# A change to a kernel

A Trainium2 kernel in raw Bass. Each change is traced through the code before it is run; then its result is given, and at the end why.

## The inputs

From the reference program:

~~~python
D_MODEL = 1024
BATCH = 1
SEQ = 1024
DEPTH = 1
CHUNK = 64
N_MIXERS = 3
N_HEADS = 16
HEAD_DIM = D_MODEL // N_HEADS
Q_BLOCK = 128
SG_CHUNK = 128
SG_WIDTH = D_MODEL
SG_GROUPS = 8
SG_GROUP_DIM = SG_WIDTH // SG_GROUPS
CONV_WIDTH = 31
D_FF = 4 * D_MODEL
N_A = (DEPTH + 2) // N_MIXERS
N_B = (DEPTH + 1) // N_MIXERS
N_C = DEPTH // N_MIXERS
EPS = 1e-6
D_MIX = D_MODEL
D_POOL = D_MIX // 4
POOL_WINDOWS = (2, 4, 8, 16)
N_POOL_GROUPS = len(POOL_WINDOWS)
POOL_GROUP = D_POOL // N_POOL_GROUPS
D_RWKV = D_MIX - D_POOL
HEAD_SIZE = 64
N_RWKV_HEADS = D_RWKV // HEAD_SIZE
D_DECAY_LORA = 64
D_AAA_LORA = 64
D_GATE_LORA = 128
D_RWKV_IN = 3 * D_RWKV + D_DECAY_LORA + D_AAA_LORA + D_GATE_LORA
D_IN = D_POOL + D_RWKV_IN
N_GROUPS = 4
EXPERTS_PER_GROUP = 8
N_EXPERTS = N_GROUPS * EXPERTS_PER_GROUP
TOP_K = 2
D_EXPERT = D_MODEL // 4
ROW_BLOCK = 128
LN_EPS = 1e-5
LNX_EPS = 64e-5
DEEPNORM_ALPHA = (2.0 * DEPTH) ** 0.25
DEEPNORM_BETA = (8.0 * DEPTH) ** -0.25
def setup_inputs(seed=0):
    out = dict(first_inputs(seed))
    for name, value in second_inputs(seed + 1).items():
        if name != "x":
            out[name + "_2"] = value
    return out
def setup_inputs(seed=0):
    import zlib
    import numpy as np
    out = dict(_drawn_inputs(seed))
    spreads = {}
    factors = {'norm_mix': 4.219,
     'fox_q_norm': 5.695,
     'fox_k_norm': 6.257,
     'a0_2': 4.622,
     'k_k_2': 23.644,
     'k_a_2': 3.193,
     'lnx_b_2': 28.92,
     'ln1_b_2': 3.768,
     'router_group_b_2': 4.998,
     'router_expert_b_2': 7.635,
     'ln2_b_2': 5.52,
     'w_up_2': 4.148,
     'lnx_g_2': 3.401}
    for name, (base, spread) in spreads.items():
        noise = np.random.default_rng([zlib.crc32(name.encode()), seed]).standard_normal(out[name].shape)
        drawn = base * np.exp(spread * noise) if base else spread * noise
        out[name] = __import__('jax').numpy.asarray(drawn.astype(out[name].dtype))
    for name, factor in factors.items():
        out[name] = (out[name] * factor).astype(out[name].dtype)
    return out
~~~

## The kernel

This version passes the check below. Parts that the changes do not touch are left out, as marked.

~~~python
from contextlib import ExitStack
import concourse.bass as bass
from concourse import mybir
F32 = mybir.dt.float32
BF16 = mybir.dt.bfloat16
I32 = mybir.dt.int32
U32 = mybir.dt.uint32
ALU = mybir.AluOpType
ACT = mybir.ActivationFunctionType
AX = mybir.AxisListType
P = 128
S = 1024
# ... lines 13 to 16 left out
HEADS = 16
# ... lines 18 to 32 left out
    def ps(self, name, shape, dt=F32):
        return self.stack.enter_context(self.nc.psum_tensor(f"{self.tag}_{name}", shape, dt))
    def sem(self, name):
        handle = self.stack.enter_context(self.nc.semaphore(f"{self.tag}_{name}"))
        USED.append(handle)
        return handle
# ... lines 39 to 80 left out
        last = nc.tensor.matmul(pmod[:, m:m + 1], lhsT=acc[m // KT][:, (m % KT) * P:(m % KT + 1) * P],
                                rhs=ones[:, 0:1], start=True, stop=True)
# ... lines 83 to 106 left out
def stage_norm_qkv(nc, x, cols1, w_ada, w_f, b_f, w_qkv, qk_gain, main, xres, modc, cols, silu, hT, wf, fb, ss, f_rows, gates, norm, gain, ident):
# ... lines 108 to 120 left out
    with Scope(nc, "qkv") as s:
# ... lines 122 to 124 left out
        ps = s.ps("ps", [P, 8, NB])
# ... lines 126 to 167 left out
        with nc.Block() as block:
# ... lines 169 to 280 left out
            def _(act):
# ... lines 282 to 289 left out
                def first(c, i):
# ... lines 291 to 294 left out
                    nc.scalar.copy(first_copy, ps[:, bank_of[c, i, "m1"], 0:HN]).then_inc(taken, 1)
# ... lines 296 to 321 left out
                for r in range(0, 2 * KT, 2):
                    act.wait_ge(turned, r + 1)
                    nc.scalar.copy(hT[:, r % KT, (r // KT) * NB:(r // KT + 1) * NB], ps[:, r % TB, :]).then_inc(taken_a, 1)
                act.wait_ge(mm_mod, 1)
                nc.scalar.copy(mod_rows, ps[:, mod_bank, :]).then_inc(rows_taken, 1)
# ... lines 327 to 333 left out
                nc.scalar.copy(fparts, ps[:, 6:8, :].rearrange("p a b -> p (a b)")).then_inc(f_copied, 1)
# ... lines 335 to 349 left out
            def _(dve):
# ... lines 351 to 370 left out
                def block_of(c, i, name):
# ... lines 372 to 452 left out
                tt(silu_wide, work[:, 0, :].unsqueeze(2).to_broadcast([P, KT, GW]),
                   cols[:, 0:KT].unsqueeze(2).to_broadcast([P, KT, GW]), ALU.mult).then_inc(silu_st, 1)
# ... lines 455 to 522 left out
        self.at = {}
    def add(self, *key):
        self.at[key] = len(self.at)
    def __getitem__(self, key):
        return self.at[key]
def attention_turns():
    first = Turns()
# ... lines 530 to 549 left out
def stage_attention(nc, x, xres, qkv, norm, gain, tail, f_rows, w_ada, w_o, silu, ada_acc, ident, ident16, future16):
    first = attention_turns()
    with Scope(nc, "att") as s:
# ... lines 553 to 578 left out
        with nc.Block() as block:
# ... lines 580 to 603 left out
            def _(pe):
# ... lines 605 to 613 left out
                def scores(g):
                    p, i = g // TT, tile_of(g)
                    if g % TT == 0:
                        pe.wait_ge(left[0], first["qk", p, 3] + 1)
# ... lines 618 to 645 left out
                def with_v(g):
# ... lines 647 to 650 left out
                    for j in range(i + 1):
                        if j % 4 == 0:
                            pe.wait_ge(left[0], first["p", g, j // 4] + 1)
# ... lines 654 to 659 left out
                def turn_r(p, half):
                    pe.wait_ge(spread, 2 * p + half + 1)
                    pe.wait_ge(left[0], first["r", p, half])
# ... lines 663 to 687 left out
            def _(dve):
                def row_max(g, c):
# ... lines 690 to 694 left out
                    for h in range(2):
                        dve.wait_ge(scored[h], m + 1)
                        if g >= 2:
                            dve.wait_ge(turned[h], (first["p", g - 2, c], part_at(g - 2, c))[h] + 1)
# ... lines 699 to 714 left out
                def out_rows(p, half):
                    dve.wait_ge(left[0], first["r", p, half] + 1)
# ... lines 717 to 755 left out
            def _(act):
                def take_qk(p, r):
                    act.wait_ge(turned[0], first["qk", p, r] + 1)
                    dst = qkv[:, 4 * (r % 2):4 * (r % 2) + 4, cols(r // 2, p)]
                    src = turn[:, 0, :].rearrange("p (a b) -> p a b", b=P)
                    if r < 2:
                        nc.scalar.copy(dst, src).then_inc(left[0], 1)
                    else:
                        nc.scalar.activation(dst, src, ACT.Identity, scale=gain[:, 2:3]).then_inc(left[0], 1)
                def take_p(g, c):
                    w = min(NB, (tile_of(g) + 1) * P - c * NB)
                    act.wait_ge(turned[0], first["p", g, c] + 1)
                    if g >= 2:
                        act.wait_ge(ov, g - 1)
                    nc.scalar.copy(probT[g % 2][:, 0, c * NB:c * NB + w], turn[:, 0, 0:w]).then_inc(left[0], 1)
                def take_r(p, half):
                    act.wait_ge(turned[0], first["r", p, half] + 1)
                    if p or half:
                        act.wait_ge(o_left, o_lefts(p, 0) if half else o_lefts(p - 1, 1))
                    nc.scalar.copy(rT, turn[:, 0, :]).then_inc(left[0], 1)
# ... lines 776 to 803 left out
            def _(pool):
                def stage(p):
                    for w in range(2):
                        heads = slice(w * HEADS + 2 * p, w * HEADS + 2 * p + 2)
# ... lines 808 to 810 left out
                def widen(p, half):
                    pool.wait_ge(inverted, 2 * p + half + 1)
                    if p:
                        pool.wait_ge(turned[0], first["r", p - 1, half] + 1)
                    nc.gpsimd.tensor_copy(rwide[:, half, :, :].rearrange("p n (h d) -> p n h d", d=HD),
                                          rinv[:, p % 2, half, :, :].unsqueeze(3).to_broadcast([P, 4, 2, HD])).then_inc(spread, 1)
# ... lines 817 to 824 left out
QB = NB // 2
# ... lines 826 to 866 left out
def stage_out_mlp(nc, main, tail, early, w1, w2, w_head, xres, ada_acc, b_ada, cols, modc, gates, ones, ident):
# ... lines 868 to 872 left out
    with Scope(nc, "mlp") as s:
# ... lines 874 to 878 left out
        ps = s.ps("ps", [P, 8, NB])
# ... lines 880 to 943 left out
        with nc.Block() as block:
# ... lines 945 to 985 left out
            def _(pe):
# ... lines 987 to 1040 left out
                def up_pair(half, j):
                    n = half * FPAIRS + j
                    b1, b2 = half * NB, half * NB + QB
# ... lines 1044 to 1051 left out
                    product(n, j, "m1", raw(0, 0), token(0, b1))
# ... lines 1053 to 1057 left out
                    product(n, j, "m7", sum_of(2), token(0, b2))
                    product(n, j, "m2", raw(0, HK), token(HK, b1))
                    pe.wait_ge(tokens, 4 * half + 4)
                    product(n, j, "m4", raw(1, HK), lambda k: T4[:, k, :])
                    product(n, j, "m3", sum_of(3), token(HK, b2))
# ... lines 1063 to 1134 left out
            def _(act):
# ... lines 1136 to 1169 left out
                for half in range(2):
                    for j in range(FPAIRS):
# ... lines 1172 to 1175 left out
                        nc.scalar.copy(first_copy, ps[:, bank(n, "m1"), 0:QB]).then_inc(taken, 1)
# ... lines 1177 to 1181 left out
                    for g in range(2 * half, 2 * half + 2):
                        if g == 2:
                            for c in range(KT):
                                act.wait_ge(x_turned, c + 1)
                                nc.scalar.copy(hT[:, c, NB:2 * NB], ps[:, 7, :]).then_inc(x_taken, 1)
                        for i in range(7):
                            act.wait_ge(whole, 7 * g + i + 1)
                            nc.scalar.copy(copies[g][:, i, :], ps[:, i, :]).then_inc(copied, 1)
# ... lines 1190 to 1354 left out
HS = 64
NPAR = 10
MU_R, MU_K, MU_V, W0, A0, K_K, K_A, R_K, LNX_G, LNX_B = range(NPAR)
WIN = 64
WPAIRS = S // P // 2
LEVELS = 6
# ... lines 1361 to 1364 left out
class Steps:
    def __init__(self, sem, names):
        self.sem, self.names = sem, names.split()
    def at(self, i, name):
        return i * len(self.names) + self.names.index(name) + 1
class Early:
    def __init__(self, scope, par_all):
# ... lines 1372 to 1375 left out
        self.cst = scope.sb("cst", [P, 4 + LEVELS + 1, WIN])
        self.head_of = scope.sb("head_of", [P, 2])
        self.keep = scope.sb("keep", [P, 2 * P])
def stage_pool(nc, main, tail, early, head_cols, pool_w, inv_count, lora_in, gate, xres, y_dram, ident, pre, A):
    PAD = 16
    LORA, POOLED = (3, 2), (1, 0)
    GROUP_ORDER = LORA + POOLED
    with Scope(nc, "pool") as s:
# ... lines 1384 to 1387 left out
        ps = s.ps("ps", [P, 8, NB])
        ws = early.rearrange("p (n k c) -> p n k c", n=4, k=KT)
        xT = main[:, :, 2 * D:3 * D]
        copies = tail.rearrange("p (m c) -> p m c", c=NB)
# ... lines 1392 to 1401 left out
        with nc.Block() as block:
# ... lines 1403 to 1456 left out
            def _(act):
                def take(half, n):
                    act.wait_ge(mm, place(half, n) + 1)
                    nc.scalar.copy(z[:, n, PAD + half * NB:PAD + (half + 1) * NB], ps[:, place(half, n), :]).then_inc(copied, 1)
# ... lines 1461 to 1467 left out
                for c in range(KT):
                    act.wait_ge(x_turned, c + 1)
                    nc.scalar.copy(xT[:, c, 0:NB], ps[:, 4 + c % 4, :]).then_inc(x_taken, 1)
# ... lines 1471 to 1475 left out
                nc.scalar.activation(lora_in[0:HS, 0, :], lora_in[0:HS, 0, :], ACT.Tanh).then_inc(bent, 1)
# ... lines 1477 to 1485 left out
            def _(dve):
# ... lines 1487 to 1498 left out
                def pool_sums(half, n):
# ... lines 1500 to 1502 left out
                    for level in range(2 + 2 * n):
                        lo = start + (2 * lag - 1) * half
                        last = level == 1 + 2 * n
                        if last:
                            done(nc.vector.tensor_tensor(dst[HS:P, lo:hi], src[HS:P, lo:hi], src[HS:P, lo - lag:hi - lag], ALU.add))
                            done(nc.vector.tensor_copy(dst[0:HS, lo:hi], src[0:HS, lo:hi]))
                        else:
                            done(nc.vector.tensor_tensor(dst[:, lo:hi], src[:, lo:hi], src[:, lo - lag:hi - lag], ALU.add))
                            src, dst, lag = dst, acc[:, (level + 1) % 2, :], 2 * lag
                    first = PAD if half == 0 else 0
# ... lines 1513 to 1515 left out
                    lo = half * NB + first
# ... lines 1517 to 1533 left out
def stage_rwkv(nc, ps, main, tail, early, pre, w_rkv, lora_up, ln_rows, lora_in, w_mix, ident):
    UT = 2 * P
    UNITS = PAIRS * WPAIRS
    NW = UT // WIN
    HALVES = P // WIN
    MID = WIN // 2 - 1
    TOP = LEVELS - 1
    with Scope(nc, "rwkv") as s:
# ... lines 1542 to 1547 left out
        level = [cst[:, 4 + n, :] for n in range(LEVELS)]
        same_place = cst[:, 4 + LEVELS, :]
# ... lines 1550 to 1560 left out
        bon = s.sb("bon", [P, 2, 2])
# ... lines 1562 to 1564 left out
        GM = tail[:, 1536:2560].rearrange("p (h w n c) -> p h w n c", h=2, w=2, n=4)
        TI = tail[:, 0:256].rearrange("p (u c) -> p u c", u=4)
        TX = tail[:, 256:512].rearrange("p (u c) -> p u c", u=4)
        XS = tail[:, 512:768].rearrange("p (u c) -> p u c", u=4)
        AW = tail[:, 2560:3072].rearrange("p (u a c) -> p u a c", u=4, a=2)
        GH = tail[:, 3072:3584].rearrange("p (u a c) -> p u a c", u=4, a=2)
        QT = s.sb("QT", [P, NW, WIN])
        ZT = s.sb("ZT", [P, NW, HS])
        ST = s.sb("ST", [P, NW, HS])
        STF = s.sb("STF", [P, HS])
        Y = s.sb("Y", [P, 2, 2, HS])
        YN = s.sb("YN", [P, 2, 2, HS])
        BV = s.sb("BV", [P, 2, 2, HS])
# ... lines 1578 to 1586 left out
        pe_l = Steps(s.sem("pe_lora"), "w a")
        pe_a = Steps(s.sem("pe_make"), "g k kk_sum r v gram")
        act_a = Steps(s.sem("act_make"), "w a k g kk_sq ep en ex fac r v")
        dve_a = Steps(s.sem("dve_make"), "par half one_ka lw scan lm lx ends fac ends_on k_d k kk ag k_a rk_of sq_max n2 "
                      "r_z r_d r sakk A B K v_z v_d v R carry fac_in")
# ... lines 1592 to 1600 stand in the diff
        act_y = Steps(s.sem("act_norm"), "y_root n0 n1 n2 n3")
        dve_y = Steps(s.sem("dve_norm"), "s0 s1 s2 s3 a0 a1 a2 a3 y_eps y_inv y_nb y_out")
        pool_y = Steps(s.sem("pool_norm"), "y_g y_bv")
        pool_a = Steps(s.sem("pool_make"), "rk")
        def units():
            return [(2 * h + w, w, h) for h in range(2) for w in range(2)]
        def rows(e):
            return slice(e * WIN, (e + 1) * WIN)
        def heads(h):
# ... lines 1610 to 1615 stand in the diff
            if not (isinstance(unit, int) and unit < 0):
                eng.wait_ge(steps.sem, steps.at(unit, name))
        def each_unit(eng, body, around_last=None):
# ... lines 1619 to 1626 left out
        with nc.Block() as block:
# ... lines 1628 to 1644 left out
            def _(pe):
                A_BANK, B_BANK = 6, 7
                def body(q, col, new_pair, prev, win, nxt):
# ... lines 1648 to 1664 left out
                    def project(n, halves):
# ... lines 1666 to 1668 left out
                        if 0 in halves:
                            if new_pair:
                                pe.wait_ge(w_in[n], 16 * new_pair)
                            if n == 0:
                                wait(pe, act_a, u, "a")
# ... lines 1674 to 1680 stand in the diff
                                last = nc.tensor.matmul(ps[heads(m), banks[half], 0:UT], lhsT=ws[heads(half), n, k, heads(m)],
                                                        rhs=columns(k, heads(half)), start=(k == 0), stop=(k == KT - 1))
                        if 2 * KT - 1 in halves:
                            last.then_inc(pe_a.sem, 1)
                    def gram(w):
                        for n in range(2):
                            at = (2 * w + n) * 2 * WIN
                            for i, h, e in quarters(w):
                                last = nc.tensor.matmul(ps[rows(e), 2 + h, at:at + 2 * WIN].rearrange("p (a b) -> p a b", a=2),
                                                        lhsT=KB[heads(h), w, 1 - n, rows(e)],
                                                        rhs=AR[heads(h), u % 2, :, w * P + e * WIN:w * P + (e + 1) * WIN],
                                                        start=True, stop=True)
                        return last
                    if win:
# ... lines 1695 to 1699 left out
                        last.then_inc(pe_w.sem, 1)
                        wait(pe, dve_w, y, "st3")
# ... lines 1702 to 1705 left out
                        last.then_inc(pe_w.sem, 1)
                    if nxt:
# ... lines 1708 to 1713 left out
                        wait(pe, act_w, y, "y1")
                        nc.tensor.matmul(ps[:, B_BANK, UT:2 * UT], lhsT=up[:, 2, :], rhs=lora_in[:, 1, bass.ds(col, UT)],
                                         start=True, stop=True).then_inc(pe_a.sem, 1)
                        project_keys()
# ... lines 1718 to 1725 stand in the diff
                        if l == 1:
                            project(0, range(0, 4))
                        if l == 2:
                            if nxt:
                                wait(pe, act_a, u, "kk_sq")
                                wait(pe, dve_w, q, "bon")
# ... lines 1732 to 1741 left out
                        if l == 5:
                            if prev:
                                if nxt:
                                    wait(pe, dve_a, u, "n2")
                                elif win:
                                    wait(pe, dve_w, q, "bon")
# ... lines 1748 to 1759 left out
                            project(2, range(1, 4))
                        if l == 4:
                            project(2, range(8, 11))
# ... lines 1763 to 1785 stand in the diff
                    if not win:
                        if nxt:
                            wait(pe, dve_a, u, "R")
# ... lines 1789 to 1792 left out
                    wait(pe, dve_w, q, f"tx{TOP}")
                    wait(pe, act_w, q, "aw1")
                    if prev:
# ... lines 1796 to 1806 stand in the diff
                    def e_out(h, w, e):
                        return ps[heads(h), (4 if w == 0 else 0) + e, 0:HS]
                    def y_from_v(w):
                        for i, h, e in quarters(w):
                            nc.tensor.matmul(y_out(h, w, e), lhsT=GM[rows(e), h, w, 3, :], rhs=tm[rows(e), w, 2, heads(h)],
                                             start=True, stop=False)
                    def y_from_h(w):
                        for i, h, e in quarters(w):
# ... lines 1815 to 1824 stand in the diff
                        return last
                    def e_state(n):
                        for h in range(2):
                            last = nc.tensor.matmul(e_out(h, n // HALVES, n % HALVES), lhsT=ZT[heads(h), n, :], rhs=ST[heads(h), n, :],
                                                    start=False, stop=True)
                        last.then_inc(pe_w.sem, 1)
                    def y_state(n):
                        for h in range(2):
                            last = nc.tensor.matmul(y_out(h, n // HALVES, n % HALVES), lhsT=QT[heads(h), n, :], rhs=ST[heads(h), n, :],
                                                    start=False, stop=True)
                        return last
                    if nxt:
                        wait(pe, act_a, u, "v")
# ... lines 1838 to 1849 stand in the diff
                    for w in range(2):
                        for i, h, e in quarters(w):
                            last = nc.tensor.matmul(ps[heads(h), e, w * HS:(w + 1) * HS], lhsT=GH[rows(e), i, 0, :],
# ... lines 1853 to 1866 stand in the diff
                    decay_and_rate(u + 1, 0)
                    wait(pe, dve_w, q, "st1")
                    wait(pe, pe_w, q, "own1")
                    e_state(2)
                    wait(pe, act_w, q, "y0")
                    y_from_v(1)
                    y_from_h(1).then_inc(pe_w.sem, 1)
# ... lines 1874 to 1876 left out
                    wait(pe, dve_w, q, "st2")
# ... lines 1878 to 1880 left out
                    wait(pe, pe_w, q, "own2")
                    y_state(2)
                    y_state(3).then_inc(pe_w.sem, 1)
                    decay_and_rate(u + 1, 1)
                def mix_first(n):
                    if n == 0:
                        pe.wait_ge(mix_in, 32)
                        wait(pe, act_w, UNITS - 1, "y1")
                        wait(pe, dve_w, UNITS - 1, "st3")
# ... lines 1890 to 1897 left out
            def _(act):
                def body(q, col, new_pair, prev, win, nxt):
# ... lines 1900 to 1903 left out
                    def copy(steps, dst, src):
                        nc.scalar.copy(dst, src).then_inc(steps.sem, 1)
                    def bank(b):
                        return ps[:, b, 0:UT]
# ... lines 1908 to 1914 stand in the diff
                        make(LW[:], ps[:, 4, 0:UT], ACT.Tanh, bias=half[:, 0:1], scale=0.5)
                        make(SA[:], ps[:, 4, UT:2 * UT], ACT.Tanh, bias=half[:, 1:2], scale=0.5)
# ... lines 1917 to 1935 stand in the diff
                        make(SQ[:], KK[:], ACT.Square)
                        make(EP[:], LM[:], ACT.Exp)
# ... lines 1938 to 1946 left out
                    if nxt:
                        wait(act, pe_a, u, "r")
                        copy(act_a, Z[:, 0, 1:], bank(6))
# ... lines 1950 to 1955 left out
                    x_out(5)
                    if nxt:
# ... lines 1958 to 1967 stand in the diff
                        for w in range(2):
                            wait(act, pe_w, q, ("y_half", "y")[w])
                            copy(act_w, Y[:, w, :, :], ps[:, 6:8, 0:HS])
                each_unit(act, body)
            @block.gpsimd
            def _(pool):
                def body(q, col, new_pair, prev, win, nxt):
                    u, y = q + 1, q - 1
                    tt = nc.gpsimd.tensor_tensor
                    if prev:
                        gain = gains[:, (y // WPAIRS) * P:(y // WPAIRS + 1) * P].unsqueeze(1).to_broadcast([P, 2, P])
# ... lines 1979 to 1985 left out
                    if win:
                        wait(pool, dve_w, q, "bon")
                        wait(pool, act_w, q, "b3")
                        tt(BV[:], tm[:, :, 2, :].rearrange("p w (h d) -> p w h d", h=2),
                           bon[:].unsqueeze(3).to_broadcast([P, 2, 2, HS]), ALU.mult).then_inc(pool_w.sem, 1)
# ... lines 1991 to 1993 left out
                each_unit(pool, body)
            @block.vector
# ... lines 1996 to 2002 stand in the diff
                    return a[:].rearrange("p (w t) -> p w t", w=2)
                def col_of(n):
                    return par[:, n:n + 1]
                def body(q, col, new_pair, prev, win, nxt):
# ... lines 2007 to 2017 left out
                    def window(need, ins_of, *args, **kw):
                        if win:
                            if need:
                                wait(dve, dve_w, q, need)
                            ins_of(*args, **kw).then_inc(dve_w.sem, 1)
                    def get(steps, unit, name, exists):
                        if exists:
                            wait(dve, steps, unit, name)
# ... lines 2026 to 2036 stand in the diff
                    make("par", ts, one_ka[:], col_of(K_A), -0.5, 1.0, ALU.mult, ALU.add)
                    get(pe_a, q, "gram", win)
                    if win:
                        wait(dve, dve_a, q, "n2")
                    for w in range(2):
                        for h in range(2):
# ... lines 2043 to 2055 stand in the diff
                    for n in range(4):
                        norm("s3" if n == 0 else None, nc.vector.bn_aggr, mv[:, n, :], stats[:, n, :])
                    norm("a3", ts, rstd[:, 0, :], mv[:, :, 1], LNX_EPS, None, ALU.add)
                    get(pe_w, q, "bonus", win)
                    get(pool_w, y, "bv", win and prev)
                    window(None, copy, bon[:].rearrange("p w h -> p (w h)"), ps[:, 5, 0:4])
# ... lines 2062 to 2064 left out
                    make("scan", tt, windows(LM), windows(L), windows(L)[:, :, MID:MID + 1].to_broadcast([P, NW, WIN]), ALU.subtract)
                    make("lm", tt, EX[:], LM[:], LW[:], ALU.subtract)
                    make("lm", copy, ends[:, 1:NW + 1], windows(LM)[:, :, WIN - 1])
                    make("ends", tt, fac_log[:], ends[:, 0:NW], windows(L)[:, :, MID], ALU.add)
                    make("fac", copy, ends[:, 0:1], ends[:, NW:NW + 1])
# ... lines 2070 to 2083 left out
                    get(act_w, q, "b3", win and nxt)
# ... lines 2085 to 2104 left out
                    get(pe_w, q, "turn", win)
# ... lines 2106 to 2109 left out
                    window(None, ts, STF[:], ST[:, 0, :], fac_in[:, 0:1], None, ALU.mult)
# ... lines 2111 to 2115 left out
                    get(pe_w, q, "q", win)
                    window(None, tt, QT[:].rearrange("p (w e) t -> p w e t", e=HALVES),
                           ps[:, 2:2 + HALVES, 0:2 * WIN].rearrange("p e (w t) -> p w e t", w=2),
                           AR[:, q % 2, 1, :].rearrange("p (w e t) -> p w e t", w=2, e=HALVES), ALU.add)
                    def state_in(n):
                        get(pe_w, q, f"e{n}", win)
                        window(f"stf{n}", stt, out=ST[:, n + 1, :], in0=ps[:, (4, 0)[n // HALVES] + n % HALVES, 0:HS],
                               scalar=fac_in[:, n:n + 1], in1=STF[:], op0=ALU.mult, op1=ALU.add)
                        if n + 1 < NW - 1:
                            window(f"st{n}", ts, STF[:], ST[:, n + 1, :], fac_in[:, n + 1:n + 2], None, ALU.mult)
                    state_in(0)
                    state_in(1)
                    make("v", copy, Z[:, :, 0:1], Z[:, :, UT:UT + 1])
                    state_in(2)
                    if new_pair is not None or not nxt:
                        window("st2", nc.vector.memset, STF[:], 0.0)
                        get(pe_w, q, "e3", win)
                        window(None, nc.vector.memset, ST[:, 0, :], 0.0)
                    else:
                        window("st2", ts, STF[:], ST[:, NW - 1, :], fac_exp[:, 0:1], None, ALU.mult)
                        get(pe_w, q, "e3", win)
                        window("stf3", stt, out=ST[:, 0, :], in0=ps[:, HALVES - 1, 0:HS], scalar=fac_exp[:, 0:1], in1=STF[:],
                               op0=ALU.mult, op1=ALU.add)
                    get(act_a, u, "fac", nxt)
                    make(None, copy, fac_in[:], fac_exp[:, 1:NW])
# ... lines 2141 to 2181 left out
def stage_mix_route(nc, ps, mixT, ws, rows, hres, h_dram, w_router, b_router, counts_in, tok_of_row, routing, w_gu, w_d, gu, dn,
# ... lines 2183 to 2187 left out
    with Scope(nc, "mixr") as s:
# ... lines 2189 to 2213 left out
        with nc.Block() as block:
# ... lines 2215 to 2293 left out
            def _(act):
                def take(t):
# ... lines 2296 to 2298 left out
                    for c in range(2):
                        nc.scalar.copy(hT[:, t % 2, 4 * c:4 * c + 4, :],
# ... lines 2301 to 2315 left out
            def _(dve):
# ... lines 2317 to 2323 left out
                def normalise(t):
# ... lines 2325 to 2330 left out
                    layer_norm_steps(nc, dve, h, stats, mv, rows[:, 0, :], rows[:, 1, :], t, done, root_ready, rooted)
# ... lines 2332 to 2338 left out
                def route(t):
# ... lines 2340 to 2346 left out
                    done(tt(by_group, el.rearrange("p (g e) -> p g e", g=GROUPS),
                            g4[:, 1, :].unsqueeze(2).to_broadcast([P, GROUPS, PER_GROUP]), ALU.mult))
                    done(ts(g4[:, 2, :], g4[:, 1, :], -1.0, FAR, ALU.add, ALU.mult))
                    done(tt(by_group, by_group, g4[:, 2, :].unsqueeze(2).to_broadcast([P, GROUPS, PER_GROUP]), ALU.add))
# ... lines 2351 to 2355 left out
                    done(tt(toh[:, :, t, :], oh[:, :, t, :], tok[:, t:t + 1].unsqueeze(2).to_broadcast([P, 2, EXPERTS]), ALU.mult))
# ... lines 2357 to 2397 left out
def stage_experts_combine(nc, h_dram, w_gu, w_d, gu, dn, xg, over, tok_of_row, routing, y_dram, room, rows, diag, hres, dest, wgt, ln_rows,
# ... lines 2399 to 2401 left out
    with Scope(nc, "ex") as s:
# ... lines 2403 to 2418 left out
        ps = s.ps("ps", [P, 2 * RING, NB])
        px, pg, ph, py = (ps[:, 2 * n:2 * n + 2, :] for n in range(4))
# ... lines 2421 to 2442 left out
        with nc.Block() as block:
            @block.sync
            def _(sp):
# ... lines 2446 to 2452 left out
                for n in range(2):
                    sp.dma_start(rows[:, n, :], ln_rows[n].partition_broadcast(P)).then_inc(r_in, 16)
# ... lines 2455 to 2629 left out
            def _(act):
                def take_x(ring, b, n):
                    nc.scalar.copy(xT[:, n % 2, :, :].rearrange("p a b -> p (a b)"),
# ... lines 2633 to 2635 left out
                def take_y(ring, b, n):
                    nc.scalar.copy(y[:, n % 2, NB:], py[:, 1, :]).then_inc(ring.y_taken_a, 1)
# ... lines 2638 to 2686 left out
            def _(dve):
# ... lines 2688 to 2707 left out
                def finish(t):
# ... lines 2709 to 2712 left out
                    nc.vector.scalar_tensor_tensor(out=hres[:, t, :], in0=y[:, t % 2, :], scalar=mv[:, t, 3:4], in1=rows[:, 1, :],
# ... lines 2714 to 2722 left out
                done(tt(more_of, row[:, 0, :].unsqueeze(2).to_broadcast([P, EXPERTS, MAX_MORE]),
                        limits.unsqueeze(1).to_broadcast([P, EXPERTS, MAX_MORE]), ALU.is_gt))
# ... lines 2725 to 2730 left out
                done(tt(past, flat(pos[:]).unsqueeze(2).to_broadcast([P, 2 * TT, MAX_MORE]),
# ... lines 2732 to 2819 left out
def first_program(nc, A, scope, xres, f_rows, consts):
# ... lines 2821 to 2834 left out
    tail = scope.sb("tail", [P, 7 * NB])
# ... lines 2836 to 2846 left out
            ps = x.ps("ps", [P, 8, NB])
# ... lines 2848 to 2866 left out
def layouts_second(np, I):
# ... lines 2868 to 2871 left out
    head = np.concatenate([pool, rw[:, 3 * dr:]], axis=1)
# ... lines 2873 to 2898 left out
    heads = (a[:, None] // 64 == np.arange(2)[None, :]).astype(np.float32)
# ... lines 2900 to 2933 left out
def kernel(**inputs):
# ... lines 2935 to 2937 left out
    I = {k: np.asarray(v) for k, v in inputs.items()}
# ... lines 2939 to 2941 left out
    for name, a in L.items():
        a = np.ascontiguousarray(a)
        arrays[f"in_{name}"] = a
        A[name] = nc.dram_tensor(f"in_{name}", a.shape, mybir.dt.from_np(a.dtype), kind="ExternalInput").ap()
    out = nc.dram_tensor("out_0", (1, S, D), F32, kind="ExternalOutput").ap()
    h_rows = nc.dram_tensor("h_rows", (S, D), F32, kind="Internal").ap()
    f_rows = nc.dram_tensor("f_rows", (HEADS, S), F32, kind="Internal").ap()
    y_rows = nc.dram_tensor("y_rows", (ROWS, D), F32, kind="Internal").ap()
    USED.clear()
    with Scope(nc, "all") as g:
        consts = constants(nc, g)
        xres = g.sb("xres", [P, TT, D])
        main, tail, early, gates, norm = first_program(nc, A, g, xres, f_rows, consts)
# ... lines 2955 to 2958 left out
~~~

## The check

Each version is built for the chip and then run in the instruction-level simulator with its race detector on. The run must end, and the outputs must be finite and agree with the reference within bounds. A version can fail by a data race, a semaphore race, a deadlock, NaN or inf, wrong values, a read of memory that it has not written, or a refusal by the build. The simulator fills memory that was never written with NaN and refuses most reads of bytes that still belong to an earlier tile.

## Change 1, to the kernel above

~~~diff
--- before.py
+++ after.py
@@ -1592,9 +1592,10 @@
         pe_w = Steps(s.sem("pe_win"), "bonus turn ak_v " +
                      " ".join(f"x{l} t{l}" for l in range(1, TOP)) + f" x{TOP} u{TOP} gh0 gh1 q z own0 "
                      "e0 own1 e1 y_half e2 own2 e3 y")
-        act_w = Steps(s.sem("act_win"), "tmkv aw0 b0 b1 b2 b3 aw1 " + " ".join(f"x{l}" for l in range(1, LEVELS)) +
+        act_w = Steps(s.sem("act_win"), "tmkv aw0 aw0_0 aw0_1 b0 b1 b2 b3 tx_0 tx_1 aw1 " + " ".join(f"x{l}" for l in range(1, LEVELS)) +
                       " gh0 gh1 z y0 y1")
-        dve_w = Steps(s.sem("dve_win"), "gb0 gb1 gb2 gb3 ab0 tx0 gk ti0 bon ti1 tx1 ti2 tx2 ti3 tx3 ti4 tx4 tx5 "
+        dve_w = Steps(s.sem("dve_win"), "gb0 gb1 gb2 gb3 ab0 ab1 tx0_0 tx0 gk ti0_0 ti0 bon ti1 tx1_0 tx1_1 tx1 ti2 tx2_0 tx2_1 tx2 "
+                      "ti3 tx3_0 tx3_1 tx3 ti4 tx4_0 tx4_1 tx4 tx5 "
                       "stf0 q st0 stf1 st1 stf2 st2 stf3 st3")
         pool_w = Steps(s.sem("pool_win"), "bv")
         pe_y = Steps(s.sem("pe_norm"), "back")
@@ -1610,6 +1611,8 @@
             return slice(h * HS, (h + 1) * HS)
         def places():
             return [(i, w, h, e) for i, w, h in units() for e in range(HALVES)]
+        def crossed():
+            return [(2 * h + w, w, h, e, e ^ h) for w in range(2) for h in range(2) for e in range(HALVES)]
         def quarters(w):
             return [(2 * h + w, h, e) for h in range(2) for e in range(HALVES)]
         def wait(eng, steps, unit, name):
@@ -1674,7 +1677,7 @@
                             else:
                                 wait(pe, act_a, u, "g")
                                 if win:
-                                    wait(pe, act_w, q, "b3")
+                                    wait(pe, act_w, q, "aw1")
                         for at in halves:
                             k, half = at // 2, at % 2
                             for m in range(2):
@@ -1718,8 +1721,8 @@
                     if win:
                         wait(pe, act_w, q, "b3")
                         wait(pe, dve_w, q, "gk")
-                        for i, w, h, e in places():
-                            last = nc.tensor.matmul(ps[rows(e), 0, i * HS:(i + 1) * HS], lhsT=GM[rows(e), h, w, 2, :],
+                        for i, w, h, e, to in crossed():
+                            last = nc.tensor.matmul(ps[rows(to), h, w * HS:(w + 1) * HS], lhsT=GM[rows(e), h, w, 2, :],
                                                     rhs=tm[rows(e), w, 2, heads(h)], start=True, stop=True)
                         last.then_inc(pe_w.sem, 1)
                     def between(l):
@@ -1763,23 +1766,26 @@
                     for l in range(1, LEVELS):
                         if win:
                             wait(pe, dve_w, q, f"ti{l - 1}")
-                            for i, w, h, e in places():
-                                last = nc.tensor.matmul(ps[rows(e), 2, i * WIN:(i + 1) * WIN], lhsT=GM[rows(e), h, w, 0, :],
+                            for i, w, h, e, to in crossed():
+                                last = nc.tensor.matmul(ps[rows(to), 2 + h, w * WIN:(w + 1) * WIN], lhsT=GM[rows(e), h, w, 0, :],
                                                         rhs=TI[rows(e), i, :], start=True, stop=True)
                             last.then_inc(pe_w.sem, 1)
                         between(l)
                         if win:
                             wait(pe, act_w, q, f"x{l}")
-                            wait(pe, dve_w, q, f"tx{l - 1}")
+                            if l == 1:
+                                wait(pe, act_w, q, "tx_1")
+                            else:
+                                wait(pe, dve_w, q, f"tx{l - 1}")
                             if l == TOP and nxt:
                                 wait(pe, dve_a, u, "r_z")
-                            for i, w, h, e in places():
+                            for i, w, h, e, at in crossed():
                                 if l < TOP:
-                                    last = nc.tensor.matmul(ps[rows(e), 3, i * WIN:(i + 1) * WIN], lhsT=TX[rows(e), i, :],
-                                                            rhs=XS[rows(e), i, :], start=True, stop=True)
+                                    last = nc.tensor.matmul(ps[rows(e), 2 + h, w * WIN:(w + 1) * WIN], lhsT=TX[rows(at), i, :],
+                                                            rhs=XS[rows(at), i, :], start=True, stop=True)
                                 else:
-                                    last = nc.tensor.matmul(ps[rows(e), 4, i * WIN:(i + 1) * WIN], lhsT=XS[rows(e), i, :],
-                                                            rhs=TX[rows(e), i, :], start=True, stop=True)
+                                    last = nc.tensor.matmul(ps[rows(at), 4, i * WIN:(i + 1) * WIN], lhsT=XS[rows(at), i, :],
+                                                            rhs=TX[rows(at), i, :], start=True, stop=True)
                             last.then_inc(pe_w.sem, 1)
                         behind(l)
                     project(2, range(13, 16))
@@ -1796,11 +1802,11 @@
                         wait(pe, dve_y, y, "y_out")
                     elif nxt:
                         wait(pe, dve_a, u, "n2")
-                    for head in range(2):
-                        for i, w, h, e in places():
-                            if h == head:
-                                last = nc.tensor.matmul(ps[rows(e), 5 - h, i * P:(i + 1) * P], lhsT=TX[rows(e), i, :],
-                                                        rhs=AW[rows(e), i, :, :].rearrange("p a b -> p (a b)"), start=True, stop=True)
+                    for tile in range(2):
+                        for i, w, h, e, at in crossed():
+                            if w == tile:
+                                last = nc.tensor.matmul(ps[rows(e), 4 - 2 * w + h, 0:P], lhsT=TX[rows(at), i, :],
+                                                        rhs=AW[rows(at), i, :, :].rearrange("p a b -> p (a b)"), start=True, stop=True)
                         last.then_inc(pe_w.sem, 1)
                     def y_out(h, w, e):
                         return ps[rows(e), 6 + h, 0:HS]
@@ -1815,10 +1821,11 @@
                             last = nc.tensor.matmul(y_out(h, w, e), lhsT=GM[rows(e), h, w, 1, :], rhs=GH[rows(e), i, 1, :],
                                                     start=False, stop=False)
                         return last
-                    def e_own(w):
+                    def e_from_v(w):
                         for i, h, e in quarters(w):
                             nc.tensor.matmul(e_out(h, w, e), lhsT=tm[rows(e), w, 1, heads(h)], rhs=tm[rows(e), w, 2, heads(h)],
                                              start=True, stop=False)
+                    def e_from_h(w):
                         for i, h, e in quarters(w):
                             last = nc.tensor.matmul(e_out(h, w, e), lhsT=tm[rows(e), w, 0, heads(h)], rhs=GH[rows(e), i, 1, :],
                                                     start=False, stop=False)
@@ -1838,12 +1845,13 @@
                     else:
                         wait(pe, act_w, y, "y1")
                     y_from_v(0)
-                    for head in range(2):
-                        wait(pe, act_w, q, f"gh{head}")
-                        for i, w, h, e in places():
-                            if h == head:
-                                last = nc.tensor.matmul(ps[heads(h), 2 + e, w * WIN:(w + 1) * WIN], lhsT=GH[rows(e), i, 0, :],
-                                                        rhs=GM[rows(e), h, w, 1, :], start=True, stop=True)
+                    wait(pe, act_w, q, "gh0")
+                    e_from_v(0)
+                    wait(pe, act_w, q, "gh1")
+                    for w in range(2):
+                        for i, h, e in quarters(w):
+                            last = nc.tensor.matmul(ps[heads(h), 2 + e, w * WIN:(w + 1) * WIN], lhsT=GH[rows(e), i, 0, :],
+                                                    rhs=GM[rows(e), h, w, 1, :], start=True, stop=True)
                     last.then_inc(pe_w.sem, 1)
                     if nxt:
                         wait(pe, dve_a, u, "v_z")
@@ -1853,14 +1861,15 @@
                                                     rhs=tm[rows(e), w, 0, heads(h)], start=True, stop=True)
                     last.then_inc(pe_w.sem, 1)
                     y_from_h(0)
-                    e_own(0).then_inc(pe_w.sem, 1)
+                    e_from_h(0).then_inc(pe_w.sem, 1)
                     wait(pe, act_w, q, "z")
                     wait(pe, dve_w, y, "st3")
                     wait(pe, pe_w, q, "own0")
                     e_state(0)
                     wait(pe, dve_w, q, "q")
                     y_state(0)
-                    e_own(1).then_inc(pe_w.sem, 1)
+                    e_from_v(1)
+                    e_from_h(1).then_inc(pe_w.sem, 1)
                     wait(pe, dve_w, q, "st0")
                     e_state(1)
                     y_state(1).then_inc(pe_w.sem, 1)
@@ -1908,7 +1917,7 @@
                     def x_out(l):
                         if win:
                             wait(act, pe_w, q, f"x{l}")
-                            copy(act_w, XS[:].rearrange("p u t -> p (u t)"), ps[:, 2, 0:4 * WIN])
+                            copy(act_w, XS[:].rearrange("p (h w) t -> p h (w t)", h=2), ps[:, 2:4, 0:2 * WIN])
                     if nxt:
                         wait(act, dve_a, u, "one_ka")
                         wait(act, pe_l, u, "a")
@@ -1917,19 +1926,24 @@
                     if win:
                         wait(act, pe_w, q, "turn")
                         copy(act_w, tm[:, :, 1:3, :], ps[:, 0:2, 2 * P:4 * P].rearrange("p w (a b) -> p w a b", a=2))
-                        copy(act_w, AW[:, :, 0, :].rearrange("p (h w) d -> p w h d", w=2),
-                             ps[:, 0:2, 0:P].rearrange("p w (h d) -> p w h d", h=2))
+                        copy(act_w, AW[:, 0:2, 0, :], ps[:, 0:2, 0:HS])
+                        for e in range(2):
+                            copy(act_w, AW[rows(1 - e), 2:4, 0, :], ps[rows(e), 0:2, HS:P])
                         for w in range(2):
                             for h in range(2):
                                 nc.scalar.activation(tm[:, w, 0, heads(h)], ps[:, w, P + h * HS:P + (h + 1) * HS], ACT.Identity,
                                                      scale=n2[:, w, h:h + 1]).then_inc(act_w.sem, 1)
+                        wait(act, dve_w, q, "tx0")
+                        for e in range(2):
+                            copy(act_w, TX[rows(1 - e), 2:4, :], XS[rows(e), 2:4, :])
                     if nxt:
                         wait(act, pe_a, u, "k")
                         copy(act_a, Z[:, 1, 1:], bank(7))
                         copy(act_a, mixed(u), ps[:, 7, UT:2 * UT])
                     if win:
                         wait(act, pe_w, q, "ak_v")
-                        copy(act_w, AW[:, :, 1, :], ps[:, 0, 0:4 * HS].rearrange("p (u d) -> p u d", u=4))
+                        copy(act_w, AW[:].rearrange("p (h w) a d -> p h w a d", h=2)[:, :, :, 1, :],
+                             ps[:, 0:2, 0:2 * HS].rearrange("p h (w d) -> p h w d", w=2))
                     x_out(1)
                     if nxt:
                         wait(act, dve_a, u, "kk")
@@ -1958,10 +1972,10 @@
                         wait(act, pe_a, u, "v")
                         copy(act_a, Z[:, 2, 1:], bank(7))
                     if win:
-                        for h in range(2):
-                            wait(act, pe_w, q, f"gh{h}")
-                            copy(act_w, GH[:, 2 * h:2 * h + 2, :, :].rearrange("p u a d -> p (u a d)"),
-                                 ps[:, 5 - h, 2 * h * P:(2 * h + 2) * P])
+                        for w in range(2):
+                            wait(act, pe_w, q, f"gh{w}")
+                            copy(act_w, GH[:].rearrange("p (h w) a d -> p h w (a d)", w=2)[:, :, w, :],
+                                 ps[:, 4 - 2 * w:6 - 2 * w, 0:P])
                         wait(act, pe_w, q, "z")
                         copy(act_w, ZT[:].rearrange("p (w e) d -> p w e d", e=HALVES),
                              ps[:, 0:HALVES, 0:2 * HS].rearrange("p e (w d) -> p w e d", w=2))
@@ -1996,7 +2010,9 @@
             def _(dve):
                 tt, ts, stt = nc.vector.tensor_tensor, nc.vector.tensor_scalar, nc.vector.scalar_tensor_tensor
                 copy, rec, put = nc.vector.tensor_copy, nc.vector.reciprocal, nc.vector.copy_predicated
-                block_of = [m.bitcast(U32).unsqueeze(1).to_broadcast([P, 4, WIN]) for m in level]
+                block_of = [m.bitcast(U32).unsqueeze(1).unsqueeze(1).to_broadcast([P, 2, 2, WIN]) for m in level]
+                def by_head(a):
+                    return a[:].rearrange("p (h w) t -> p h w t", h=2)
                 def windows(a):
                     return a[:].rearrange("p (n t) -> p n t", n=NW)
                 def tiles(a):
@@ -2026,11 +2042,15 @@
                     def t_in(l):
                         if l < TOP:
                             get(pe_w, q, f"t{l}", win)
-                            window(None, put, TI[:], block_of[l], ps[:, 3, 0:4 * WIN].rearrange("p (u t) -> p u t", u=4))
-                            window(f"ti{l}", nc.vector.transpose, tail[:, 256:512], tail[:, 0:256])
+                            window(None, put, by_head(TI), block_of[l],
+                                   ps[:, 2:4, 0:2 * WIN].rearrange("p h (w t) -> p h w t", w=2))
+                            window(f"ti{l}", nc.vector.transpose, tail[:, 256:384], tail[:, 0:128])
+                            for e in range(2):
+                                window(None, nc.vector.transpose, tail[rows(1 - e), 384:512], tail[rows(e), 128:256])
                         else:
                             get(pe_w, q, f"u{l}", win)
-                            window(f"tx{l - 1}", put, TX[:], block_of[l], ps[:, 4, 0:4 * WIN].rearrange("p (u t) -> p u t", u=4))
+                            window(f"tx{l - 1}", put, by_head(TX), block_of[l],
+                                   ps[:, 4, 0:4 * WIN].rearrange("p (h w t) -> p h w t", h=2, w=2))
                     get(dve_a, u - 1, "fac_in", nxt)
                     make(None, copy, par[:], par_all[:, u * NPAR:(u + 1) * NPAR] if nxt else None)
                     make("par", ts, half[:], par[:, W0:K_A + 1], 0.5, None, ALU.mult)
@@ -2043,13 +2063,16 @@
                             window(None, stt, out=GM[:, h, w, 0:2, :].rearrange("p a b -> p (a b)"),
                                    in0=ps[:, 2 + h, 4 * w * WIN:(4 * w + 2) * WIN],
                                    scalar=n2[:, w, h:h + 1], in1=causal[:, 0:2 * WIN], op0=ALU.mult, op1=ALU.mult)
-                    window("gb3", tt, TX[:].rearrange("p (h w) t -> p h w t", h=2), GM[:, :, :, 0, :],
-                           level[0].unsqueeze(1).unsqueeze(1).to_broadcast([P, 2, 2, WIN]), ALU.mult)
-                    window("ab0", tt, TX[:], TX[:], same_place.unsqueeze(1).to_broadcast([P, 4, WIN]), ALU.add)
+                    first = (TX[:, 0:2, :], XS[:, 2:4, :])
+                    for h in range(2):
+                        window("gb3", tt, first[h], GM[:, h, :, 0, :], level[0].unsqueeze(1).to_broadcast([P, 2, WIN]), ALU.mult)
+                    for h in range(2):
+                        window(f"ab{h}", tt, first[h], first[h], same_place.unsqueeze(1).to_broadcast([P, 2, WIN]), ALU.add)
                     window(None, tt, GM[:, :, :, 2:4, :].rearrange("p h w a b -> p (h w) (a b)"),
                            ps[:, 2:4, :].rearrange("p h (w a) -> p (h w) a", w=2)[:, :, 2 * WIN:4 * WIN],
                            causal[:, 2 * WIN:4 * WIN].unsqueeze(1).to_broadcast([P, 4, 2 * WIN]), ALU.mult)
-                    window("tx0", nc.vector.transpose, tail[:, 0:256], tail[:, 256:512])
+                    window("tx0_0", nc.vector.transpose, tail[:, 0:128], tail[:, 256:384])
+                    window("tx0", nc.vector.transpose, tail[:, 128:256], tail[:, 640:768])
                     get(act_w, y, "y1", prev)
                     for n in range(4):
                         norm(None, nc.vector.bn_stats, stats[:, n, :], Y[:, n // 2, n % 2, :])
~~~

### Trace

1. The diff, in order.
 - Names: `act_w` gains `aw0_0 aw0_1 tx_0 tx_1`. `dve_w` gains `ab1 tx0_0 ti0_0` and, for levels 1 to 4, `tx{l}_0 tx{l}_1`.
 - `crossed()`: unit, w, h, e and `e ^ h`.
 - `project`: wait `b3` becomes `aw1`.
 - `ak_v`: banks 0 and 1 (by h), rows crossed for h=1.
 - Level loop: x and t products both in banks 2+h, columns 0:128. TX and XS are crossed for h=1. u stays in bank 4.
 - gh: split by w, banks 4,5 then 2,3.
 - `e_own` split into `e_from_v` and `e_from_h`; q loop reordered.
 - ACT: XS copy, AW copies, new TX copies, aw1, GH copies.
 - DVE: 4-D masks, `by_head`, split transposes, `first` with half in XS.

2. Does each semaphore count match its names? ACT per window: tmkv, aw0, two crossed AW copies, b0 to b3, two TX copies, aw1, x1 to x5, gh0, gh1, z, y0, y1. The list has the same order. DVE: four `stt` (gb0..gb3), two multiplies (ab0, ab1), two adds (tx0_0, tx0), gk, two transposes (ti0_0, ti0), bon. Level 1: put (ti1), one whole transpose (tx1_0), two half transposes (tx1_1, tx1). Level 5: put gives tx5. Counts agree. In `pe_w`, gh0 and gh1 still have one increment each, and own0 and own1 come from `e_from_h`.

3. Crossed layout, h=1, w=0, e=0 (unit 2, to=1). x: GM rows 0-63 times TI rows 0-63 goes to partitions 64-127 of bank 3, columns 0:64. ACT copies `ps[:, 2:4, 0:2 * WIN]` to XS by (h, w), so XS unit 2 holds e=0 in rows 64-127. t: lhsT `TX[rows(at)]`, rhs `XS[rows(at)]`, at=1, output rows 0-63 of bank 3: uncrossed again, as TI is. At l=5 the output is `ps[rows(at), 4, ...]`, crossed as TX is. gh contracts TX and AW, both on rows(at), into rows(e): GH is uncrossed. AW part 0 is crossed by `AW[rows(1 - e), 2:4, 0, :]`, and part 1 arrives crossed from `ak_v`. The algebra is consistent.

4. The start of T. `first = (TX[:, 0:2, :], XS[:, 2:4, :])`. XS is tail 512:768, so units 2 and 3 are 640:768; TX units 0 and 1 are 256:384. The transposes read exactly those into TI 0:128 and 128:256 after waits tx0_0 and tx0. ACT waits `tx0`, then copies XS rows(e) to `TX[rows(1 - e), 2:4, :]`. PE at l=1 waits `tx_1` for that half; its earlier wait on ti0 covers the DVE half. At later levels the transposes write TI rows(e) to tail 384:512 on rows(1-e). A shift by 64 partitions moves whole 32-row blocks, so the blocks keep their place.

5. Can PE read TX while DVE rewrites it? `t_in(1)` waits t1 before any transpose, and at l=2 PE waits tx1, the last of the three. TI is rewritten by the put at l=2 after t2, whose PE wait on tx1 covers the transposes that read TI. No opening there.

6. Banks 2 and 3. x1 overwrites columns 0:128 of both after ti0, which follows gk, the DVE's last read of gram. t overwrites x after ACT's `x{l}`; the next x waits ti{l}, after the put has read the bank. Row tiles: bank 3, partitions 0-63, is written from rows 64-127 by x (e=1) and by t (e=0, at=1), so x and t use one row tile per bank and quadrant. The Trainium skill's PSUM page makes two row tiles of one tiling mode in one bank and quadrant at the same time an error; x and t make none here.

7. Banks 0 and 1. `ak_v` waits b3, which follows all ACT reads of the turned data, the crossed AW copies included. Bank 1 is now live until aw1. `banks` is left out, but the project branch changed to `aw1` fits a v half that lands in bank 1, and z waits `v_z`. Could aw1 close a cycle? ACT needs tx0, k and ak_v before aw1. DVE reaches tx0 from gram and n2 in the printed lines; PE issues the keys and ak_v before the level loop, where project(0) and project(2) stand. Project 0 does not take this branch. No cycle appears.

8. Banks 4 and 5. gh0 writes both after tx5 and the y_out or n2 wait. `e_from_v(0)` starts after `gh0` has been copied out, with start=True once per bank 4+e and partition half h. q and z use banks 2,3 and 0,1, so nothing printed clears these bits before `e_from_h(0)`. The same holds for `e_from_v(1)` in banks 0 and 1, after wait z. The group's sum is unchanged.

9. XS across engines and units. DVE writes XS 2:4 for a new window. The prior XS reader is PE at u5, and DVE waited `u5` before the tx5 put. ACT's x1 copy overwrites XS after PE x1, which waited ti0, so the DVE transpose of XS has finished.

10. XS within ACT. tx_0 and tx_1 read XS 2:4, and the x1 copy later writes XS. Does a wait separate them? x1 waits only PE's x1, and PE had waited ti0, b3 and gk, not tx_1. So this write-after-read has ACT's own order alone. The aw1 copy lies between, and the Trainium skill calls the ScalarE queue strict FIFO. Its measured stale cases are read-after-write, where the reader runs ahead of a pending write. Here the earlier instruction reads and the later one writes the same rows, after a further whole copy. The passing code does order such pairs elsewhere, as in `window("st2", nc.vector.memset, STF[:], 0.0)`, so a strict detector remains the one risk.

11. Operands. The partition-shifting copies and transposes start at 0 or 64; copies from PSUM are on ACT or DVE, none on GpSimd. Matmuls from rows(e) to the other column half already exist in `e_out`. Two-input DVE operations start at partition 0 in both inputs. `put` has 4-D operands of [P, 2, 2, 64] on all three. GH reads 128 columns that gh has written on both row halves, so no unwritten bytes.

12. Weighing. Counts, layout, banks and waits close on the printed lines. The riskiest new access is the TX half that ACT copies from XS; `wait(pe, act_w, q, "tx_1")` and `wait(act, dve_w, q, "tx0")` close its data flow. The residue is the unfenced ACT read-then-write of XS in step 10, possible as a reported race but with in-order execution behind it. The forecast is a pass.

Verdict before the run: it passes the check (chance of passing: 75 in 100).

### Result

The version failed with a data race.

~~~text
RaceCondition: Single-core race (core 0)
WRITE(all_tail) without proper synchronization with prior op READ(all_tail) which is Activation instruction #543, but this WRITE is only synchronized with Activation instructions through #542.
Prior Instruction I-20828 : ACT TensorCopy wait:S[rwkv_dve_win]>=8 out=[dt.float32@all_tail_set+229760:[[3584, 64], [1, 128]]] in=[dt.float32@all_tail_set+640:[[3584, 64], [1, 128]]]  update:S[rwkv_act_win]++1
Current Instruction I-20836 : ACT TensorCopy wait:S[rwkv_pe_win]>=4 out=[dt.float32@all_tail_set+512:[[3584, 128], [1, 256]]] in=[dt.float32@mixing_ps_set+1024:[[4096, 128], [512, 2], [1, 128]]]  update:S[rwkv_act_win]++1
~~~

## Trying a fix

Step 10 found this pair. Instruction #543, reading from +640 after `rwkv_dve_win` reaches 8 (`tx0`), is the e=0 `TX` copy. The write at +512 is `x_out(1)`. Its wait orders ACT only through #542, so it must also wait for `tx_1`.

~~~diff
--- before.py
+++ after.py
@@ -1918,4 +1918,6 @@
                         if win:
                             wait(act, pe_w, q, f"x{l}")
+                            if l == 1:
+                                wait(act, act_w, q, "tx_1")
                             copy(act_w, XS[:].rearrange("p (h w) t -> p h (w t)", h=2), ps[:, 2:4, 0:2 * WIN])
                     if nxt:
~~~

Both crossed copies increment `act_w` before the new wait, so `tx_1` covers both reads and the wait closes no cycle. No semaphore count or allocation changes. Later overwrites of `XS` and `TX` are already ordered through `t1`, `x5` and `u5`. The remaining risk is a second fault in left-out lines, especially the use of bank 1 by the projections or the changed order of the accumulation groups. A pass is more likely than not. Chance of passing: 82 in 100.

The patched version passed the check.

The run confirms the missing order in `x_out(1)`; the patched version was not run on a chip. The added wait cures the fault. It gives up only a possible overlap of the crossed copies' tail with the x1 copy. "Must also wait" is too strong: PE's `wait(pe, act_w, q, "tx_1")`, placed before its x1 product, would order the copy too. The forecast's remark on projections touches left-out lines; the patch rests on none.

## Why change 1 failed

The message shows the fault: here ACT's write to `XS` needs a wait or an explicit drain that covers ACT's own earlier read of the same bytes. Before the change, DVE built all of `TX` and no printed ACT line read `XS`, so PE's `x{l}` was enough for the copy. On a chip harm is unlikely (not run): the Trainium skill's PSUM page calls ScalarE strict FIFO, and the aw1 copy stands between.

The trace in hindsight. The facts in step 10 hold; the weighing of them in steps 10 and 12 went wrong. Step 10 found the pair and the missing link, then discounted it with "the Trainium skill calls the ScalarE queue strict FIFO", though it kept a strict detector as "the one risk". Step 12 claimed that "Counts, layout, banks and waits close on the printed lines" while this wait was missing, and took in-order execution as enough to forecast a pass.

The printed code pointed the other way: step 10 itself cited `window("st2", nc.vector.memset, STF[:], 0.0)`, where DVE waits for its own earlier read of `STF` before rewriting it. `wait(pe, pe_w, q, "own0")` is another wait of an engine on its own semaphore. A pair left without one was therefore a concrete fault to forecast, not a residue.

Step 9 ordered the x1 copy only after the DVE transpose and left the two ACT readers of `XS` to step 10; its own claim holds. The counts in step 2 agree with the message, and the pass of the patched version shows no further fault in the rest of the change under this check.

To carry over. When a change adds a read of a buffer that the same engine later overwrites, follow the overwriting instruction's wait back and check that it covers the new read. This checker does not take ScalarE queue order for that.
